# Reordering the kernel's opening: first modulation rows, norm spread, rope angle tables and the first low-part weight split across engines

A Trainium2 kernel in raw Bass, reviewed for correctness before it was run.

## The reference

~~~python
import jax, jax.numpy as jnp
from jax import lax
import numpy as np
D_MODEL = 1024
BATCH = 1
SEQ = 1024
DEPTH = 2
CHUNK = 64
N_MIXERS = 3
HEAD_DIM = 64
ROPE_THETA = 10000.0
NORM_EPS = 1e-6
SWA_HEADS = D_MODEL // HEAD_DIM
SWA_KV_HEADS = SWA_HEADS // 8
SWA_GROUP = SWA_HEADS // SWA_KV_HEADS
SWA_WINDOW = 128
SWA_WINDOW_CHUNKS = SWA_WINDOW // CHUNK
SWA_KEYS = SWA_WINDOW_CHUNKS * CHUNK
SWA_Q_WIDTH = SWA_HEADS * HEAD_DIM
SWA_KV_WIDTH = SWA_KV_HEADS * HEAD_DIM
GMLP_BLOCK = 128
GMLP_WIDTH = 2 * D_MODEL
GMLP_GROUPS = 8
GMLP_GROUP_WIDTH = GMLP_WIDTH // GMLP_GROUPS
SB_HEADS = D_MODEL // HEAD_DIM
SB_BLOCK = 128
MLP_HIDDEN = 4 * D_MODEL
N_SWA_LAYERS = (DEPTH + N_MIXERS - 1) // N_MIXERS
N_GMLP_LAYERS = (DEPTH + N_MIXERS - 2) // N_MIXERS
N_SB_LAYERS = (DEPTH + N_MIXERS - 3) // N_MIXERS
MAX_POS_OFFSET = 4096
kernel_name = 'hybrid_chunk_causal_swa_gmlp_stickbreaking_trunk'
def rms_norm(x, gain):
    xf = x.astype(jnp.float32)
    y = xf * lax.rsqrt(jnp.mean(xf * xf, axis=-1, keepdims=True) + NORM_EPS)
    return (y * gain.astype(jnp.float32)).astype(x.dtype)
def layer_norm(x, gain):
    xf = x.astype(jnp.float32)
    mu = jnp.mean(xf, axis=-1, keepdims=True)
    var = jnp.mean(jnp.square(xf - mu), axis=-1, keepdims=True)
    return ((xf - mu) * lax.rsqrt(var + NORM_EPS) * gain.astype(jnp.float32)).astype(x.dtype)
def rope(x, positions):
    d = x.shape[-1]
    inv_freq = ROPE_THETA ** (-jnp.arange(0, d, 2, dtype=jnp.float32) / d)
    ang = positions.astype(jnp.float32)[..., None] * inv_freq
    cos = jnp.cos(ang)[:, :, None, :]
    sin = jnp.sin(ang)[:, :, None, :]
    xf = x.astype(jnp.float32)
    x1, x2 = jnp.split(xf, 2, axis=-1)
    out = jnp.concatenate([x1 * cos - x2 * sin, x2 * cos + x1 * sin], axis=-1)
    return out.astype(x.dtype)
def swa_sink_attention(h, positions, w_qkv, q_gain, k_gain, sinks, w_o):
    B, S, _ = h.shape
    n_chunks = S // CHUNK
    q, k, v = jnp.split(h @ w_qkv, [SWA_Q_WIDTH, SWA_Q_WIDTH + SWA_KV_WIDTH], axis=-1)
    q = q.reshape(B, S, SWA_HEADS, HEAD_DIM)
    k = k.reshape(B, S, SWA_KV_HEADS, HEAD_DIM)
    v = v.reshape(B, S, SWA_KV_HEADS, HEAD_DIM)
    q = rope(rms_norm(q, q_gain), positions)
    k = rope(rms_norm(k, k_gain), positions)
    q = q.reshape(B, n_chunks, CHUNK, SWA_KV_HEADS, SWA_GROUP, HEAD_DIM)
    k = k.reshape(B, n_chunks, CHUNK, SWA_KV_HEADS, HEAD_DIM)
    v = v.reshape(B, n_chunks, CHUNK, SWA_KV_HEADS, HEAD_DIM)
    def shift(t, lag):
        if lag == 0:
            return t
        return jnp.pad(t, ((0, 0), (lag, 0), (0, 0), (0, 0), (0, 0)))[:, :n_chunks]
    lags = range(SWA_WINDOW_CHUNKS - 1, -1, -1)
    kk = jnp.concatenate([shift(k, j) for j in lags], axis=2)
    vv = jnp.concatenate([shift(v, j) for j in lags], axis=2)
    key_lag = (SWA_WINDOW_CHUNKS - 1) - jnp.arange(SWA_KEYS) // CHUNK
    valid = (jnp.arange(n_chunks)[:, None] - key_lag[None, :]) >= 0
    scores = jnp.einsum('bnqhgd,bnkhd->bnhgqk', q, kk).astype(jnp.float32) * (HEAD_DIM ** -0.5)
    scores = jnp.where(valid[None, :, None, None, None, :], scores, -jnp.inf)
    sink = sinks.astype(jnp.float32).reshape(SWA_KV_HEADS, SWA_GROUP)[None, None, :, :, None, None]
    m = jnp.maximum(jnp.max(scores, axis=-1, keepdims=True), sink)
    p = jnp.exp(scores - m)
    probs = p / (jnp.sum(p, axis=-1, keepdims=True) + jnp.exp(sink - m))
    o = jnp.einsum('bnhgqk,bnkhd->bnqhgd', probs.astype(vv.dtype), vv)
    return o.reshape(B, S, SWA_Q_WIDTH) @ w_o
def gmlp_spatial_gating(h, w_uv, v_gain, w_s, s_bias, w_o):
    B, S, _ = h.shape
    n_blocks = S // GMLP_BLOCK
    uv = jax.nn.gelu(h @ w_uv, approximate=False)
    u, v = jnp.split(uv, 2, axis=-1)
    v = layer_norm(v, v_gain)
    v = v.reshape(B, n_blocks, GMLP_BLOCK, GMLP_GROUPS, GMLP_GROUP_WIDTH)
    chunk_of = jnp.arange(GMLP_BLOCK) // CHUNK
    mask = chunk_of[None, :] <= chunk_of[:, None]
    w = jnp.where(mask[None], w_s, 0).astype(v.dtype)
    s = jnp.einsum('gij,bnjgc->bnigc', w, v) + s_bias.T[None, None, :, :, None].astype(v.dtype)
    return (u * s.reshape(B, S, GMLP_WIDTH)) @ w_o
def stick_breaking_attention(h, w_qkv, w_o):
    B, S, _ = h.shape
    q, k, v = jnp.split(h @ w_qkv, 3, axis=-1)
    q = q.reshape(B, S, SB_HEADS, HEAD_DIM)
    k = k.reshape(B, S, SB_HEADS, HEAD_DIM)
    v = v.reshape(B, S, SB_HEADS, HEAD_DIM)
    outs = []
    for n in range(S // SB_BLOCK):
        q0 = n * SB_BLOCK
        kl = q0 + SB_BLOCK
        z = jnp.einsum('bqhd,bkhd->bhqk', q[:, q0:kl], k[:, :kl]).astype(jnp.float32) * (HEAD_DIM ** -0.5)
        t_q = q0 + jnp.arange(SB_BLOCK)
        t_k = jnp.arange(kl)
        causal = t_k[None, :] < t_q[:, None]
        log_keep = jnp.where(causal, -jax.nn.softplus(z), 0.0)
        later = lax.cumsum(log_keep, axis=3, reverse=True) - log_keep
        a = jnp.where(causal, jnp.exp(jax.nn.log_sigmoid(z) + later), 0.0)
        outs.append(jnp.einsum('bhqk,bkhd->bqhd', a.astype(v.dtype), v[:, :kl]))
    o = jnp.concatenate(outs, axis=1).reshape(B, S, SB_HEADS * HEAD_DIM)
    return o @ w_o
def squared_relu_mlp(h, w1, w2):
    return jnp.square(jax.nn.relu(h @ w1)) @ w2
def setup_inputs(seed: int = 0) -> dict:
    key = jax.random.key(seed)
    ks = jax.random.split(key, 24)
    nrm = jax.random.normal
    f32 = jnp.float32
    D = D_MODEL
    x = nrm(ks[0], (BATCH, SEQ, D), f32)
    c = nrm(ks[1], (BATCH, D), f32)
    offsets = jax.random.randint(ks[2], (BATCH, 1), 0, MAX_POS_OFFSET, dtype=jnp.int32)
    positions = offsets + jnp.arange(SEQ, dtype=jnp.int32)[None, :]
    norm1_gain = 1.0 + 0.02 * nrm(ks[3], (DEPTH, D), f32)
    norm2_gain = 1.0 + 0.02 * nrm(ks[4], (DEPTH, D), f32)
    mod_w = nrm(ks[5], (DEPTH, D, 6 * D), f32) * (0.5 * D ** -0.5)
    mod_b = 0.02 * nrm(ks[6], (DEPTH, 6 * D), f32)
    swa_w_qkv = nrm(ks[7], (N_SWA_LAYERS, D, SWA_Q_WIDTH + 2 * SWA_KV_WIDTH), f32) * D ** -0.5
    swa_q_gain = 1.0 + 0.02 * nrm(ks[8], (N_SWA_LAYERS, HEAD_DIM), f32)
    swa_k_gain = 1.0 + 0.02 * nrm(ks[9], (N_SWA_LAYERS, HEAD_DIM), f32)
    swa_sinks = 0.5 * nrm(ks[10], (N_SWA_LAYERS, SWA_HEADS), f32)
    swa_w_o = nrm(ks[11], (N_SWA_LAYERS, SWA_Q_WIDTH, D), f32) * SWA_Q_WIDTH ** -0.5
    gmlp_w_uv = nrm(ks[12], (N_GMLP_LAYERS, D, 2 * GMLP_WIDTH), f32) * D ** -0.5
    gmlp_v_gain = 1.0 + 0.02 * nrm(ks[13], (N_GMLP_LAYERS, GMLP_WIDTH), f32)
    gmlp_w_s = nrm(ks[14], (N_GMLP_LAYERS, GMLP_GROUPS, GMLP_BLOCK, GMLP_BLOCK), f32) * GMLP_BLOCK ** -0.5
    gmlp_s_bias = 1.0 + 0.1 * nrm(ks[15], (N_GMLP_LAYERS, GMLP_GROUPS, GMLP_BLOCK), f32)
    gmlp_w_o = nrm(ks[16], (N_GMLP_LAYERS, GMLP_WIDTH, D), f32) * GMLP_WIDTH ** -0.5
    sb_w_qkv = nrm(ks[17], (N_SB_LAYERS, D, 3 * SB_HEADS * HEAD_DIM), f32) * D ** -0.5
    sb_w_o = nrm(ks[18], (N_SB_LAYERS, SB_HEADS * HEAD_DIM, D), f32) * (SB_HEADS * HEAD_DIM) ** -0.5
    mlp_w1 = nrm(ks[19], (DEPTH, D, MLP_HIDDEN), f32) * D ** -0.5
    mlp_w2 = nrm(ks[20], (DEPTH, MLP_HIDDEN, D), f32) * MLP_HIDDEN ** -0.5
    return {'x': x, 'c': c, 'positions': positions,
            'norm1_gain': norm1_gain, 'norm2_gain': norm2_gain, 'mod_w': mod_w, 'mod_b': mod_b,
            'swa_w_qkv': swa_w_qkv, 'swa_q_gain': swa_q_gain, 'swa_k_gain': swa_k_gain,
            'swa_sinks': swa_sinks, 'swa_w_o': swa_w_o,
            'gmlp_w_uv': gmlp_w_uv, 'gmlp_v_gain': gmlp_v_gain, 'gmlp_w_s': gmlp_w_s,
            'gmlp_s_bias': gmlp_s_bias, 'gmlp_w_o': gmlp_w_o,
            'sb_w_qkv': sb_w_qkv, 'sb_w_o': sb_w_o,
            'mlp_w1': mlp_w1, 'mlp_w2': mlp_w2}
def reference(x, c, positions, norm1_gain, norm2_gain, mod_w, mod_b,
              swa_w_qkv, swa_q_gain, swa_k_gain, swa_sinks, swa_w_o,
              gmlp_w_uv, gmlp_v_gain, gmlp_w_s, gmlp_s_bias, gmlp_w_o,
              sb_w_qkv, sb_w_o, mlp_w1, mlp_w2):
    cond = jax.nn.silu(c)
    for i in range(DEPTH):
        mod = (cond @ mod_w[i] + mod_b[i])[:, None, :]
        shift1, scale1, gate1, shift2, scale2, gate2 = jnp.split(mod, 6, axis=-1)
        h = rms_norm(x, norm1_gain[i]) * (1 + scale1) + shift1
        kind, slot = i % N_MIXERS, i // N_MIXERS
        if kind == 0:
            y = swa_sink_attention(h, positions, swa_w_qkv[slot], swa_q_gain[slot],
                                   swa_k_gain[slot], swa_sinks[slot], swa_w_o[slot])
        elif kind == 1:
            y = gmlp_spatial_gating(h, gmlp_w_uv[slot], gmlp_v_gain[slot], gmlp_w_s[slot],
                                    gmlp_s_bias[slot], gmlp_w_o[slot])
        else:
            y = stick_breaking_attention(h, sb_w_qkv[slot], sb_w_o[slot])
        x = x + gate1 * y
        h = rms_norm(x, norm2_gain[i]) * (1 + scale2) + shift2
        x = x + gate2 * squared_relu_mlp(h, mlp_w1[i], mlp_w2[i])
    return x
_drawn_inputs = setup_inputs
def setup_inputs(seed=0):
    import zlib
    import numpy as np
    out = dict(_drawn_inputs(seed))
    spreads = {}
    factors = {'norm1_gain': 8.0,
     'norm2_gain': 4.695,
     'swa_q_gain': 8.0,
     'swa_k_gain': 8.0,
     'swa_sinks': 8.0,
     'gmlp_v_gain': 8.0,
     'gmlp_s_bias': 2.919}
    for name, (base, spread) in spreads.items():
        noise = np.random.default_rng([zlib.crc32(name.encode()), seed]).standard_normal(out[name].shape)
        drawn = base * np.exp(spread * noise) if base else spread * noise
        out[name] = __import__('jax').numpy.asarray(drawn.astype(out[name].dtype))
    for name, factor in factors.items():
        out[name] = (out[name] * factor).astype(out[name].dtype)
    return out
~~~

## The kernel before

This version passed the check below.

Parts that the change does not touch are left out, as marked.

~~~python
import concourse.bass as bass
from concourse import mybir
from contextlib import ExitStack
D = 1024
S = 1024
P = 128
KC = D // P
HALF = 512
HEADS, KV, HD = 16, 2, 64
GROUP = HEADS // KV
CHUNK = 64
NCH = S // CHUNK
PAD = CHUNK
HIDDEN = 4 * D
MLP_GROUPS = HIDDEN // D
GWIDTH = 2 * D
VCH = GWIDTH // P
EPS = 1e-6
MAGIC = 12582912.0
TWO_PI_1 = 6.28125
TWO_PI_2 = 0.0019350051879882812
TWO_PI_3 = 3.019915981956753e-07
PI = 3.1415925
TWO_PI = 6.283185307179586
LAG = 3
ROWS_BY_TENSOR = 1
U_K, U_Q, U_V = 0, 1, KC + 1
Q_ORDER = (0, 2, 1, 3)
STEPS = 2 * NCH
QSLOTS = 6
U_WO = KC + 2
PLAIN_PAIRS = 2
MLP_UNITS = 2 * PLAIN_PAIRS + KC
U_FAST = [U_WO + 2 * KC + (MLP_UNITS + KC) * layer for layer in range(3)]
W_FIRST = U_FAST[0] - KC
W_GV = W_FIRST + 2 * KC * MLP_GROUPS
W_GU = W_GV + VCH
W_SECOND = W_GU + 4 * KC
PRODUCTS = 7
DOWN_PAIRS = KC // 2
BANK = (0, 1, 0, 1, 0, 2, 0)
FRESH = (0, 1, 5)
WRITES = ((0, 0), (1, 1), (0, 1), (0, 1), (1, 1), (0, 0), (1, 0))
AFTER = {3: 3, 4: 2, 5: 1}
U_SECOND = U_WO + KC
SCALED = ((0, 1), (2, 3), (4,), (5, 6), (7,), (8, 9), (), ())
LATE_ROWS = ((0, 0, 1, 2, 1, 2, 2), (0, 0, 1, 0, 1, 1, 2, 1, 2))
LATE_ORDER = (0, 1, 2, 3, 4, 5, 6, 7, 14, 15, 8, 9, 10, 11, 12, 13)
HIGHS = tuple(tuple(k for k in ks if k < KC) for ks in SCALED)
O_B11, O_T1, O_T2, O_B22, O_T3, O_B21, O_T4, O_B12 = range(8)
BLOCKS = (O_B12, O_B22, O_B11, O_B21)
OUTPUTS = 7
QUADS = 4
POOL_LOWS = 3
UP_PAIRS = MLP_GROUPS * QUADS
FAST_UP = UP_PAIRS - PLAIN_PAIRS
DOWN_GROUPS = (MLP_GROUPS - 1, 1, MLP_GROUPS)
FIRST_OUT = (0, VCH // 2, 0)
OUT_BLOCKS = 4
ALL_PAIRS = tuple(FAST_UP + g * DOWN_PAIRS for g in DOWN_GROUPS)
A11, A12, A21, A22 = range(4)
S_1, S_2, S_4, S_3 = range(4)
SUM_OF = {S_3: 1, S_1: 2, S_2: 3, S_4: 4}
COUPLE_SUM = {S_1: 0, S_2: 2, S_4: 4, S_3: 6}
COUPLE_PLACE = {S_1: 0, S_2: 2, S_4: 0, S_3: 2}
ROWS_AT = (3, 4, 6, 7, 9, 10, 12, 13)
V_FAST = VCH // 2 - PLAIN_PAIRS
V_ROWS = ((0, 1, 1, 0, 2, 2, 2), (1, 2, 1, 2, 2, 0, 0), (0, 1, 1, 1, 2, 2, 2),
          (1, 1, 1, 2, 2, 0, 0), (0, 1, 1, 1, 2, 2, 2), (1, 1, 1, 2, 2, 0, 0))
COLUMNS_AFTER = ((1, 6), (3, 6), (5, 6))
GATE_ROWS = (9, 11, 13, 14, 15, 16, 18, 20)
TURNS_AFTER = ((0, 5), (0, 6), (1, 1), (1, 2))
BLENDS = ((4, 5, 7, 8), (3, 4, 6, 7)) + 6 * ((2, 3, 5, 6),)
GATED = (0, 1, 2, 4, 3, 5, 7, 6)
GO_ORDER = (0, 2, 4, 6, 1, 3, 5, 7)
CLOSE = {O_B11: 0, O_B21: 1, O_B12: 2, O_B22: 3}
BEFORE = {2: 0, 3: 1, 4: 2, 6: 4}
PLACED = ((0, 0, 0), (1, 0, 0), (1, 4, 1), (0, 4, 1), (1, 0, 1), (0, 4, 0), (1, 4, 0))
PREPARED = {1: 1, 2: 2, 4: 3, 6: 4}
SHIFT1, SCALE1, GATE1, SHIFT2, SCALE2, GATE2 = range(6)
PARTS = 12
def build(nc, x_in, c_in, pos_in, weights, mod_w, cols, mats, ws_in, bias_in, q_dram, v_dram, out):
    f32, f32r, i32 = mybir.dt.float32, mybir.dt.float32r, mybir.dt.int32
    ALU = mybir.AluOpType
    ACT = mybir.ActivationFunctionType
    X = mybir.AxisListType.X
    ctx = ExitStack()
    with ctx:
        def sb(name, shape, dt=f32, where=ctx):
            return where.enter_context(nc.sbuf_tensor(name, shape, dt))
        def sem(name):
            return ctx.enter_context(nc.semaphore(name))
# ... lines 93 to 142 left out
        hid_dram = [nc.dram_tensor(f"hid_dram{i}", (UP_PAIRS, OUTPUTS + 1, P, HALF), f32, kind="Internal").ap() for i in range(3)]
        pp = [ctx.enter_context(nc.psum_tensor(f"pp{i}", [P, S], f32)) for i in range(4)]
# ... lines 145 to 148 left out
        qgain_a, qgain_b = qgain[:, 0:1], qgain[:, 1:2]
        inv_freq = colt[:, o + 3:o + 4]
        eps = colt[:, o + 4:o + 5]
        vgain0 = o + 5
        sink0 = vgain0 + VCH
        sel_q = colt[:, sink0 + 8:sink0 + 12]
        sel_k = colt[:, sink0 + 12:sink0 + 14]
        raw_in = [sem("raw_in0"), sem("raw_in1")]
        hi_done, lo_done = sem("hi_done"), sem("lo_done")
        gemm = sem("gemm")
        evac = [sem("evac0"), sem("evac1")]
        c_ld, const_in = sem("c_ld"), sem("const_in")
        x_ld = [sem(f"x_ld{i}") for i in range(4)]
        mf_in = [sem(f"mf_in{i}") for i in range(2 * KC)]
        pos_s, pos_f, pos_b = sem("pos_s"), sem("pos_f"), sem("pos_b")
        first_used, row_cols, inv_done = sem("first_used"), sem("row_cols"), sem("inv_done")
        dv = sem("dv")
        cexp, angle, trig = sem("cexp"), sem("angle"), sem("trig")
        mt_in = [sem("mt_in0"), sem("mt_in1")]
        mt_used = sem("mt_used")
        mf_used = sem("mf_used")
        mod_mm, mod_done = sem("mod_mm"), sem("mod_done")
        sq_done, ss_done = sem("sq_done"), sem("ss_done")
        ss_mm, sd_done, rs_done = sem("ss_mm"), sem("sd_done"), sem("rs_done")
        rb_done, bc_done = sem("rb_done"), sem("bc_done")
        t_done, nh_done, h_done = sem("t_done"), sem("nh_done"), sem("h_done")
        q_sq, q_sum, q_ss, q_sd = sem("q_sq"), sem("q_sum"), sem("q_ss"), sem("q_sd")
# ... lines 176 to 207 left out
        RING_MLP, RING_GV = 2 * KC, 4 * KC
# ... lines 209 to 428 left out
        def _(sp):
# ... lines 430 to 432 left out
            sp.dma_start(ident[:, :], mats[:, 0, :]).then_inc(const_in, 16)
            sp.dma_start(qa[0:1, 0, :].bitcast(i32), pos_in[0:1, :]).then_inc(pos_s, 16)
            for i in range(4):
                sp.dma_start(x[:, 2 * i:2 * i + 2, :], x_in[:, 2 * i:2 * i + 2, :]).then_inc(x_ld[i], 16)
# ... lines 437 to 440 left out
            def load_block(pair, s, skip=0):
                sp.wait_ge(lo_done, pair * 2 + (s - 1))
                sp.dma_start(w_raw[:, s, :, :], weights[pair * 2 + (s + skip)]).then_inc(raw_in[s], 16)
            def load_blocks(first, last, skip):
# ... lines 445 to 447 left out
            def load_fast(L):
# ... lines 449 to 513 left out
                for pair in range(PLAIN_PAIRS):
                    for s in range(2):
                        sp.wait_ge(lo_done, 2 * (L.first + pair) + s - 1)
                        sp.dma_start(w_raw[:, s, :, :], weights[L.up_row(pair, s)]).then_inc(raw_in[s], 16)
                sp.wait_ge(lo_done, 2 * (L.first + PLAIN_PAIRS) - 1)
                load_quad(0, A11)
                load_quad(0, A12)
                sp.wait_ge(lo_done, 2 * (L.first + PLAIN_PAIRS))
                load_quad(0, A21)
                load_quad(0, A22)
# ... lines 524 to 615 left out
                        sp.dma_start(out[2 * q + m, :, columns_of(half)], x[:, 2 * q + m, columns_of(half)]).then_inc(saved, 16)
            sp.wait_ge(saved, 16 * 2 * KC)
        @block.gpsimd
        def _(pool):
            def split_lo(pair, s):
                pool.wait_ge(hi_done, pair * 2 + (s + 1))
                nc.gpsimd.tensor_tensor(out=w_lo[:, s, :, :], in0=w_raw[:, s, :, :],
                                        in1=w_hi[:, s, :, :].bitcast(f32), op=ALU.subtract).then_inc(lo_done, 1)
            nc.gpsimd.memset(kf[:, 0:PAD], 0.0).then_inc(pads, 1)
            nc.gpsimd.memset(vt[:, 0:PAD], 0.0).then_inc(v_pad, 1)
            pool.wait_ge(pads, 1)
            pool.wait_ge(v_pad, 1)
            with pool.Fori(1, U_WO // 2) as pair:
                for s in range(2):
                    split_lo(pair, s)
            split_lo(U_WO // 2, 0)
            def normalise(t, b):
                pool.wait_ge(p_sum, t + 1)
                nc.gpsimd.tensor_tensor(out=pr[:, b, :, 0:P], in0=pr[:, b, :, 0:P],
                                        in1=small[:, b, 3, :].unsqueeze(2).to_broadcast([P, 4, P]),
                                        op=ALU.mult).then_inc(p_norm, 1)
            with pool.Fori(0, NCH // 2) as m:
                for b in range(4):
                    normalise(m * 4 + b, b)
            split_lo(U_WO // 2, 1)
            def fast_weights(L):
                def sum_of(n, r):
# ... lines 643 to 694 left out
                pool.wait_ge(hi_done, 2 * L.first + 3)
                second_low(1).then_inc(lo_done, 1)
                split_lo(L.first + 1, 1)
                for r in (S_3, S_1, S_2, S_4):
# ... lines 699 to 740 left out
            def split_units(first, last):
                pool.wait_ge(lo_done, first * 2)
                with pool.Fori(first, last) as pair:
                    for s in range(2):
                        split_lo(pair, s)
            split_units(U_WO // 2 + 1, U_SECOND // 2 + 1)
            for L in fast:
                pool.wait_ge(lo_done, 2 * L.first + 2)
                fast_weights(L)
                if L.closes:
                    split_units(L.first + PLAIN_PAIRS, L.first + PLAIN_PAIRS + DOWN_PAIRS + 1)
        @block.scalar
        def _(act):
# ... lines 754 to 766 left out
            def deviations(n, half):
                act.wait_ge(ss_mm, 2 * n + half + 1)
                nc.scalar.activation(root[:, 4 * half:4 * half + 4], pp[2][:, HALF * half:HALF * half + 4], ACT.Sqrt,
                                     bias=eps, scale=1.0 / D).then_inc(sd_done, 1)
            def norm(n):
                act.wait_ge(mod_done, 3 * n + 2)
# ... lines 773 to 777 left out
            def closing(pair0, n):
# ... lines 779 to 785 left out
                def high(k, s, half):
                    act.wait_ge(t_done, k + split_count(n, half, 0))
                    scaled = tmp[:, s, columns_of(half)]
                    if n:
                        scaled = g_f[:, bass.ds(k, 1), columns_of(half)].rearrange("p a s -> p (a s)")
                    nc.scalar.activation(h_hi[:, bass.ds(k, 1), columns_of(half)].rearrange("p a s -> p (a s)"),
                                         scaled, ACT.Identity,
                                         bias=mod[:, 3 * n, bass.ds(k, 1)]).then_inc(nh_done, 1)
                with act.Fori(0, KC // 2) as i:
# ... lines 795 to 799 left out
                    for k in HIGHS[u]:
                        high(k, k % 2, 0)
                deviations(n, 1)
                with act.Fori(0, KC // 2) as i:
                    for s in range(2):
                        high(i * 2 + s, s, 1)
            act.wait_ge(c_ld, 16)
            nc.scalar.activation(cond[:, 1, :], cond[:, 0, :], ACT.Exp, scale=-1.0).then_inc(cexp, 1)
            for k in range(KC):
                if k % 2 == 0:
                    act.wait_ge(x_ld[k // 2], 16)
                nc.scalar.activation(square_tile(k), x[:, k, :], ACT.Square).then_inc(sq_done, 1)
            act.wait_ge(angle, 1)
            nc.scalar.activation(cos[:, :], cos[:, :], ACT.Sin).then_inc(trig, 1)
            nc.scalar.activation(sin[:, :], sin[:, :], ACT.Sin).then_inc(trig, 1)
            act.wait_ge(const_in, 48)
            nc.scalar.activation(root[:, 0:1], eps, ACT.Sqrt)
            act.wait_ge(ss_done, KC)
            for half in range(2):
                nc.scalar.activation(tmp[0:1, 1, columns_of(half)], pp[0][0:1, columns_of(half)], ACT.Sqrt,
                                     bias=eps[0:1, :], scale=1.0 / D).then_inc(sd_done, 1)
            for half in range(2):
                act.wait_ge(inv_done, half + 1)
                nc.scalar.activation(mod_t[:, 0, columns_of(half)].rearrange("p (b m) -> p b m", m=P),
                                     inv[:, 4 * half:4 * half + 4].unsqueeze(2).to_broadcast([P, 4, P]),
                                     ACT.Copy).then_inc(rb_done, 1)
            split_hi(0, 0)
            split_hi(0, 1)
            norm(0)
            def head_roots(c, heads):
                act.wait_ge(q_ss, c + 1)
                nc.scalar.activation(root[:, 0:heads * KC], pp[2][:, 0:heads * KC], ACT.Sqrt,
                                     bias=eps, scale=1.0 / HD).then_inc(q_sd, 1)
                act.wait_ge(q_rc, c + 1)
                spread = tmp[:, 1, :].rearrange("p (b r h d) -> p b r h d", b=KC, h=heads, d=HD // 2)
# ... lines 835 to 846 left out
                act.wait_ge(evac[1], j + 1)
                nc.scalar.activation(tmp[:, 0, :], qa[:, 1 - j % 2, :], ACT.Square).then_inc(q_sq, 1)
            load_mod(0, 0)
            load_mod(1, 1)
            act.wait_ge(gemm, U_K + 1)
            nc.scalar.activation(tmp[:, 0, :], pp[0][:, :], ACT.Square).then_inc(q_sq, 1)
            nc.scalar.activation(qa[:, 0, :], pp[0][:, :], ACT.Copy, scale=kgain).then_inc(evac[0], 1)
            split_hi(1, 0)
            act.wait_ge(evac[0], 1)
            act.dma_start(qb[0:64, 0, :], qa[64:128, 0, :]).then_inc(k_swap, 16)
            act.dma_start(qb[64:128, 0, :], qa[0:64, 0, :]).then_inc(k_swap, 16)
            first_copy(0)
            head_roots(0, KV)
            load_mod(2, 0)
            load_mod(3, 1)
            first_square(0)
            for j in range(4):
                slot = 1 - j % 2
                act.wait_ge(gemm, U_Q + 2 * j + 2)
                nc.scalar.activation(qb[:, slot, :], pp[0][:, :], ACT.Copy).then_inc(evac[0], 1)
                act.wait_ge(q_bc, j + 1)
                act.wait_ge(evac[0], j + 2)
                nc.scalar.activation(tmp[:, 1, :], qb[:, slot, :], ACT.Square).then_inc(q_sq, 1)
                split_hi(j + 2, 0)
                if j == 0:
# ... lines 872 to 932 left out
            def fast_mlp(L):
# ... lines 934 to 1052 left out
                def gate_inputs(n, t):
# ... lines 1054 to 1056 left out
                    for half in range(2):
                        if (n, t) == (V_FAST, 5 - 3 * half):
                            act.wait_ge(v_aggr, 2 - half)
                            nc.scalar.activation(vscale[:, 0, 4 * half:4 * half + 4], vmean[:, 4 * half:4 * half + 4, 1], ACT.Sqrt,
                                                 bias=eps).then_inc(v_sd, 1)
                            nc.scalar.activation(root[:, 0:1], root[:, 0:1], ACT.Gelu)
                    for k in blends_at(n, t, 1):
# ... lines 1064 to 1206 left out
        def _(dve):
            chain = [0]
            def own(ins):
                chain[0] += 1
                ins.then_inc(dv, 1)
                dve.wait_ge(dv, chain[0])
            V = nc.vector
            def scale_add(tile, k, counter):
                V.scalar_tensor_tensor(out=mod_acc[:, :], in0=tile, scalar=cond[:, 2, bass.ds(k, 1)],
                                       in1=mod_acc[:, :], op0=ALU.mult, op1=ALU.add).then_inc(counter, 1)
            def mod_step(q, k, slot, loads, tile=None):
                dve.wait_ge(mt_in[slot], loads * 16)
# ... lines 1219 to 1242 left out
            def closing(pair0, n, gate, late=False, first=None):
                def residual_half(i, s, half):
# ... lines 1245 to 1247 left out
                    V.scalar_tensor_tensor(out=xn, in0=pp[s][:, columns_of(half)], scalar=mod[:, gate, bass.ds(i * 2 + s, 1)],
                                           in1=xn, op0=ALU.mult, op1=ALU.add).then_inc(evac[s], 1)
                def add_half(i, s, half):
                    before = i * 2 + (squares(n, half) - KC + s)
                    dve.wait_ge(sq_done, before + 1)
                    dve.wait_ge(ss_done, before)
                    V.tensor_tensor(out=sumsq[:, columns_of(half)], in0=sumsq[:, columns_of(half)],
                                    in1=tmp[:, s, columns_of(half)], op=ALU.add).then_inc(ss_done, 1)
                def split_lo(u):
                    seq = pair0 * 2 + KC + u + 2
                    dve.wait_ge(hi_done, seq + 1)
                    dve.wait_ge(lo_done, seq)
                    V.tensor_tensor(out=w_lo[:, u % 2, :, :], in0=w_raw[:, u % 2, :, :],
                                    in1=w_hi[:, u % 2, :, :].bitcast(f32), op=ALU.subtract).then_inc(lo_done, 1)
                def done(i, s, half):
                    residual_half(i, s, half)
# ... lines 1264 to 1272 left out
                def scaled_tile(k, s, half):
                    if n:
                        return g_f[:, bass.ds(k, 1), columns_of(half)].rearrange("p a s -> p (a s)")
                    return tmp[:, s, columns_of(half)]
                def scaled(k, s, half):
                    V.scalar_tensor_tensor(out=scaled_tile(k, s, half),
                                           in0=x[:, bass.ds(k, 1), columns_of(half)].rearrange("p a s -> p (a s)"),
                                           scalar=amp[:, n, bass.ds(k, 1)], in1=pp[2][:, columns_of(half)],
                                           op0=ALU.mult, op1=ALU.mult).then_inc(t_done, 1)
                def low(k, s, half):
                    dve.wait_ge(nh_done, k + split_count(n, half, 0))
# ... lines 1284 to 1305 left out
                for u in range(KC):
# ... lines 1307 to 1310 left out
                    if u == 0:
                        dve.wait_ge(bc_done, 2 * n + 1)
                    for k in SCALED[u]:
                        if k >= 2:
# ... lines 1315 to 1323 left out
                if late:
                    late_rows(LATE_ROWS[1][KC])
                dve.wait_ge(bc_done, 2 * n + 2)
                scaled(0, 0, 1)
                scaled(1, 1, 1)
                with dve.Fori(0, KC // 2 - 1) as i:
                    for s in range(2):
                        low(i * 2 + s, s, 1)
                        scaled(i * 2 + (s + 2), s, 1)
                low(KC - 2, 0, 1)
                low(KC - 1, 1, 1)
                if late:
                    mod_part(5, pp[1])
            own(V.memset(inv[:, :], 0.0))
            dve.wait_ge(cexp, 1)
            own(V.tensor_scalar(cond[:, 1, :], cond[:, 1, :], 1.0, None, ALU.add))
            own(V.reciprocal(cond[:, 1, :], cond[:, 1, :]))
            own(V.tensor_tensor(out=cond[:, 2, :], in0=cond[:, 0, :], in1=cond[:, 1, :], op=ALU.mult))
            dve.wait_ge(pos_s, 16)
            V.tensor_copy(qa[0:1, 1, :], qa[0:1, 0, :].bitcast(i32)).then_inc(pos_f, 1)
            dve.wait_ge(const_in, 48)
            own(V.tensor_scalar(qgain[:, :], colt[:, o:o + 2], HD ** -0.5, None, ALU.mult))
            dve.wait_ge(pos_b, 1)
            own(V.tensor_scalar(sin[:, :], pp[1][:, :], inv_freq, None, ALU.mult))
            own(V.tensor_scalar(cos[:, :], sin[:, :], 1.0 / TWO_PI, MAGIC, ALU.mult, ALU.add))
            own(V.tensor_scalar(cos[:, :], cos[:, :], MAGIC, None, ALU.subtract))
            for part in (TWO_PI_1, TWO_PI_2, TWO_PI_3):
                own(V.scalar_tensor_tensor(out=sin[:, :], in0=cos[:, :], scalar=-part, in1=sin[:, :],
                                           op0=ALU.mult, op1=ALU.add))
            own(V.tensor_scalar(sin[:, :], sin[:, :], -PI, PI, ALU.max, ALU.min))
            own(V.scalar_tensor_tensor(out=cos[:, :], in0=sin[:, :], scalar=-1.0, in1=sin[:, :],
                                       op0=ALU.mult, op1=ALU.max))
            V.tensor_scalar(cos[:, :], cos[:, :], -1.0, PI / 2, ALU.mult, ALU.add).then_inc(angle, 1)
            def first_row(q, n):
                acc = mod_acc[:, :] if q < KC else qa[:, 0, :]
                k = q % KC
                dve.wait_ge(mf_in[q], 16)
                if n:
                    dve.wait_ge(first_used, n)
                if q in (0, KC + ROWS_BY_TENSOR):
                    V.tensor_scalar(acc, mod_first[:, q, :], cond[:, 2, k:k + 1], None, ALU.mult).then_inc(first_used, 1)
                else:
                    V.scalar_tensor_tensor(out=acc, in0=mod_first[:, q, :], scalar=cond[:, 2, k:k + 1],
                                           in1=acc, op0=ALU.mult, op1=ALU.add).then_inc(first_used, 1)
            def first_part(count, part, bias_row):
                dve.wait_ge(mod_mm, count)
                V.tensor_reduce(out=col_sum[:, :], in_=pp[3][:, :].rearrange("p (k c) -> p k c", c=P), axis=X,
                                op=ALU.add).then_inc(col_summed, 1)
                dve.wait_ge(col_summed, count)
                V.tensor_tensor(out=mod[:, part, :], in0=col_sum[:, :], in1=bias_row, op=ALU.add).then_inc(mod_done, 1)
            def first_low(s):
                dve.wait_ge(hi_done, s + 1)
                V.tensor_tensor(out=w_lo[:, s, :, :], in0=w_raw[:, s, :, :],
                                in1=w_hi[:, s, :, :].bitcast(f32), op=ALU.subtract).then_inc(lo_done, 1)
            def scaled(k, s):
                if not static(k) or k >= 2:
                    dve.wait_ge(h_done, k - 1)
                V.scalar_tensor_tensor(out=tmp[:, s, :], in0=x[:, bass.ds(k, 1), :].rearrange("p a s -> p (a s)"),
                                       scalar=amp[:, 0, bass.ds(k, 1)], in1=pp[2][:, :],
                                       op0=ALU.mult, op1=ALU.mult).then_inc(t_done, 1)
            def low(k, s):
                dve.wait_ge(nh_done, k + 1)
                V.scalar_tensor_tensor(out=h_lo[:, bass.ds(k, 1), :].rearrange("p a s -> p (a s)"),
                                       in0=tmp[:, s, :], scalar=mod[:, 0, bass.ds(k, 1)],
                                       in1=h_hi[:, bass.ds(k, 1), :].rearrange("p a s -> p (a s)").bitcast(f32),
                                       op0=ALU.add, op1=ALU.subtract).then_inc(h_done, 1)
            for q in range(KC):
                first_row(q, q)
            rows = [KC + ROWS_BY_TENSOR + i for i in range(KC - ROWS_BY_TENSOR)]
            first_row(rows[0], KC)
            first_row(rows[1], KC + 1)
            for half in range(2):
                dve.wait_ge(ss_mm, half + 1)
                V.reciprocal(inv[:, 4 * half:4 * half + 4], pp[2][:, HALF * half:HALF * half + 4]).then_inc(inv_done, 1)
            first_row(rows[2], KC + 2)
            first_row(rows[3], KC + 3)
            first_part(1, SCALE1, mod_b(SCALE1))
            dve.wait_ge(mod_done, 1)
            own(V.scalar_tensor_tensor(out=amp[:, 0, :], in0=mod[:, SCALE1, :], scalar=1.0, in1=ngain(0),
                                       op0=ALU.add, op1=ALU.mult))
            first_row(rows[4], KC + 4)
            first_row(rows[5], KC + 5)
            dve.wait_ge(row_cols, 1)
            own(V.tensor_tensor(out=shift_b[:, :], in0=pp[1][:, 0:KC], in1=mod_b(SHIFT1), op=ALU.add))
            first_row(rows[6], KC + 6)
            dve.wait_ge(bc_done, 2)
            scaled(0, 0)
            scaled(1, 1)
            first_part(2, SHIFT1, shift_b[:, :])
            first_low(0)
            dve.wait_ge(mod_done, 2)
            low(0, 0)
            scaled(2, 0)
            low(1, 1)
            first_low(1)
            scaled(3, 1)
            with dve.Fori(1, KC // 2 - 1) as i:
                for s in range(2):
                    low(i * 2 + s, s)
                    scaled(i * 2 + (s + 2), s)
            low(KC - 2, 0)
            low(KC - 1, 1)
            V.memset(mod_acc[:, :], 0.0).then_inc(acc_zero, 1)
            dve.wait_ge(acc_zero, 1)
            mod_q = [0]
            def mods(count):
                for _ in range(count):
                    q = mod_q[0]
                    mod_step(q, q % KC, q % 2, q // 2 + 1)
                    mod_q[0] += 1
            def head_reciprocals(c, heads):
                dve.wait_ge(q_sd, c + 1)
                V.reciprocal(inv[:, 0:heads * KC], root[:, 0:heads * KC]).then_inc(q_rc, 1)
            head_reciprocals(0, KV)
            mods(2)
            dve.wait_ge(trig, 2)
            dve.wait_ge(k_swap, 32)
            own(V.tensor_tensor(out=oa[:, 0, :], in0=qa[:, 0, :], in1=cos[:, :], op=ALU.mult))
            own(V.tensor_tensor(out=qb[:, 0, :], in0=qb[:, 0, :], in1=sin[:, :], op=ALU.mult))
            for r, op in ((slice(0, 64), ALU.subtract), (slice(64, 128), ALU.add)):
                own(V.tensor_tensor(out=oa[r, 0, :], in0=oa[r, 0, :], in1=qb[r, 0, :], op=op))
            dve.wait_ge(q_bc, 1)
            V.tensor_tensor(out=oa[:, 0, :], in0=oa[:, 0, :], in1=pp[2][:, :], op=ALU.mult).then_inc(k_roped, 2)
            def sinks(t):
                V.tensor_copy(score_tile(t)[:, :, :, P:P + 1], sink_columns(0)).then_inc(sinks_in, 1)
            def normed(j, parts=(oa, ob)):
                dve.wait_ge(q_turned, j + 1)
                dve.wait_ge(q_bc, j + 2)
                for part in parts:
                    V.tensor_tensor(out=part[:, 1 - j % 2, :], in0=part[:, 1 - j % 2, :], in1=pp[2][:, :],
                                    op=ALU.mult).then_inc(q_cs, 1)
            for j in range(4):
                slot = 1 - j % 2
# ... lines 1457 to 1493 left out
            def maxima(t):
# ... lines 1495 to 1504 left out
                V.tensor_reduce(out=small[:, b, 0, :].rearrange("p (a b) -> p a b", a=2), in_=sc[:, :, :, lo:], axis=X,
                                op=ALU.max, negate=True).then_inc(p_max, 1)
            def probs_copy(t):
                dve.wait_ge(p_tr, t + 1)
# ... lines 1509 to 1528 left out
            def fast_mlp(L):
# ... lines 1530 to 1562 left out
                def squared(j, o, src, by):
                    V.scalar_tensor_tensor(out=L.output(j, o), in0=src, scalar=0.0, in1=by, op0=ALU.max, op1=ALU.mult).then_inc(u_quad, 1)
                def output_diff(j, o, a, b):
                    V.tensor_tensor(out=L.output(j, o), in0=L.output(j, a), in1=L.output(j, b), op=ALU.subtract).then_inc(u_diff, 1)
# ... lines 1567 to 1654 left out
                def down_step(n, t):
# ... lines 1656 to 1661 left out
                    V.scalar_tensor_tensor(out=xn, in0=L.product_banks(n)[BANK[t]],
                                           scalar=mod[:, L.gate, 2 * q + m:2 * q + m + 1],
                                           in1=xn, op0=ALU.mult, op1=ALU.add).then_inc(x_ev, 1)
                    if 1 <= t <= 4:
                        weight_low(n, t + 2)
# ... lines 1667 to 1712 left out
                def gate_row(k):
                    dve.wait_ge(mt_in[k % 2], 16 * (RING_GV // 2 + k // 2) + 16)
                    if k == 0:
                        V.tensor_scalar(mod_acc[:, :], tmp[:, 0, :], cond[:, 2, 0:1], None, ALU.mult).then_inc(mt_used, 1)
                        return
                    dve.wait_ge(mt_used, RING_GV + 6 * KC + k)
# ... lines 1719 to 1727 left out
                def use_row(r):
# ... lines 1729 to 1731 left out
                    if r % 16 < 2:
                        V.tensor_scalar(part, v_row[r % 4], cond[:, 2, k:k + 1], None, ALU.mult).then_inc(mt_used, 1)
                        return
                    dve.wait_ge(mt_used, RING_GV + r - 1)
                    V.scalar_tensor_tensor(out=part, in0=v_row[r % 4], scalar=cond[:, 2, k:k + 1], in1=part,
                                           op0=ALU.mult, op1=ALU.add).then_inc(mt_used, 1)
                def rows_part(i):
                    part = 2 * QUADS + i
# ... lines 1740 to 1770 left out
                def scale(k):
# ... lines 1772 to 1774 left out
                    V.scalar_tensor_tensor(out=s, in0=s, scalar=colt[:, vgain0 + c:vgain0 + c + 1],
                                           in1=biases[k // 4 % 2].unsqueeze(1).to_broadcast([P, 4, P]),
                                           op0=ALU.mult, op1=ALU.add).then_inc(s_gain, 1)
                def gate(k):
                    i, q = k // 4, k % 4
# ... lines 1780 to 1782 left out
                    block = L.output(j, BLOCKS[q])
                    V.tensor_tensor(out=block, in0=mixed(k), in1=block, op=ALU.mult).then_inc(u_quad, 1)
                    if L.summed(j):
                        if q == 1:
# ... lines 1787 to 1802 left out
                def u_step(n):
                    for t in range(PRODUCTS):
# ... lines 1805 to 1808 left out
                        for half in range(2):
# ... lines 1810 to 1814 left out
                            if (n, t) == (V_FAST, 6 - 3 * half):
                                dve.wait_ge(v_sd, 2 - half)
                                own(V.reciprocal(vscale[:, 0, 4 * half:4 * half + 4], vscale[:, 0, 4 * half:4 * half + 4]))
                                V.scalar_tensor_tensor(out=vscale[:, 1, 4 * half:4 * half + 4], in0=vmean[:, 4 * half:4 * half + 4, 0],
                                                       scalar=-1.0, in1=vscale[:, 0, 4 * half:4 * half + 4],
                                                       op0=ALU.mult, op1=ALU.mult).then_inc(v_sc, 1)
                        gate_slot(n, t)
                        if t == 0:
# ... lines 1823 to 1874 left out
        def _(pe):
            T = nc.tensor
            def ready(pair, s):
                pe.wait_ge(lo_done, pair * 2 + (s + 1))
                if not static(pair) or pair:
                    pe.wait_ge(evac[s], pair)
# ... lines 1881 to 1945 left out
            def opening_pair(pair, n, tiles=(None, None)):
                for s in range(2):
                    if tiles[0] is None:
                        ready(pair, s)
                    else:
                        pe.wait_ge(lo_done, pair * 2 + (s + 1))
                        if s == 1:
                            pe.wait_ge(evac[0], pair)
# ... lines 1954 to 1991 left out
            def token_squares(n, half):
# ... lines 1993 to 1997 left out
                last.then_inc(ss_mm, 1)
            def spread_norm(n, half):
                pe.wait_ge(rb_done, 2 * n + half + 1)
                for b in range(4 * half, 4 * half + 4):
                    last = T.transpose(pp[2][:, P * b:P * b + P], mod_t[:, 0, P * b:P * b + P], ident[:, :])
                last.then_inc(bc_done, 1)
            pe.wait_ge(const_in, 48)
            pe.wait_ge(pos_f, 1)
            for half in range(2):
                last = T.matmul(pp[1][:, columns_of(half)], ones[0:1, :], qa[0:1, 1, columns_of(half)],
                                start=True, stop=True)
            last.then_inc(pos_b, 1)
            for k in range(KC):
                pe.wait_ge(sq_done, k + 1)
                for half in range(2):
                    last = T.matmul(pp[0][:, columns_of(half)], ones[:, :], square_tile(k)[:, columns_of(half)],
                                    start=k == 0, stop=k == KC - 1)
                last.then_inc(ss_done, 1)
            for half in range(2):
                pe.wait_ge(sd_done, half + 1)
                for b in range(4):
                    at = HALF * half + P * b
                    last = T.matmul(pp[2][:, HALF * half + b:HALF * half + b + 1], tmp[0:1, 1, at:at + P], ones[0:1, 0:1],
                                    start=True, stop=True)
                last.then_inc(ss_mm, 1)
            mod_columns(0, first_used, KC)
            pe.wait_ge(angle, 1)
            for k in range(ROWS_BY_TENSOR):
                pe.wait_ge(mf_in[KC + k], 16)
            for b in range(KC):
                for k in range(ROWS_BY_TENSOR):
                    last = T.matmul(pp[1][:, b:b + 1], mod_first[:, KC + k, P * b:P * b + P], cond[:, 2, k:k + 1],
                                    start=k == 0, stop=k == ROWS_BY_TENSOR - 1)
            last.then_inc(row_cols, 1)
            for half in range(2):
                spread_norm(0, half)
            mod_columns(1, first_used, 2 * KC - ROWS_BY_TENSOR, qa[:, 0, :])
            def head_squares(c):
                if c == 0:
                    pe.wait_ge(q_sq, 1)
                else:
                    pe.wait_ge(q_sum, c)
                if c == 1:
                    pe.wait_ge(k_roped, 2)
                elif c:
                    pe.wait_ge(q_cs, 2 * (c - 1))
                token_sums(*((4, sel_q) if c else (KV, sel_k)), q_ss)
            def head_spread(c):
# ... lines 2046 to 2132 left out
            def fast_mlp(L):
                def turn(k):
                    j, turned = k // 4, k % 4
                    pe.wait_ge(v_gelu, max(4 * j + 2 + turned // 2 * 2, 4))
                    if k >= 2:
                        pe.wait_ge(v_copied, k - 1)
# ... lines 2139 to 2154 left out
                def plain_unit(pair, s, tile, turns=()):
                    if s == 0:
                        pe.wait_ge(half_low, L.layer + 1)
                    else:
                        pe.wait_ge(lo_done, 2 * pair + s + 1)
                    for k in range(KC):
                        if (s, k) == (0, QUADS):
                            pe.wait_ge(lo_done, 2 * pair + 1)
                        last = products(s, k, h_hi, h_lo, tile=tile)
                        if k in (2, 5):
# ... lines 2165 to 2253 left out
def kernel(x, c, positions, norm1_gain, norm2_gain, mod_w, mod_b, swa_w_qkv, swa_q_gain, swa_k_gain,
# ... lines 2255 to 2287 left out
    cols = np.concatenate(
        [columns(g) for g in (f["n1"][0], f["n2"][0], f["n1"][1], f["n2"][1])]
        + [columns(f["mb"].reshape(-1))]
        + [a[:, None] for a in (half[0], half[1], kgain, np.tile(freq, 4), np.full(P, EPS, np.float32))]
# ... lines 2292 to 2307 left out
    dram = {k: nc.dram_tensor(k, a.shape, mybir.dt.from_np(a.dtype), kind="ExternalInput").ap() for k, a in arrays.items()}
    q_dram = nc.dram_tensor("q_dram", (NCH, KV, HD, GROUP, CHUNK), mybir.dt.float32, kind="Internal").ap()
    v_dram = nc.dram_tensor("v_dram", (VCH, P, S), mybir.dt.float32, kind="Internal").ap()
    out = nc.dram_tensor("out", (KC, P, S), mybir.dt.float32, kind="ExternalOutput").ap()
# ... lines 2312 to 2315 left out
~~~

## The change

The change shortens the path from the inputs to the first normalised activations. Two rows of the shift modulation now go through the tensor engine instead of one, the norm broadcast runs before them, and the first low-part weight split moves from the vector engine to the pool engine. The last steps of the rope angle reduction and both `Sin` activations move behind the first normalisation, just ahead of where the K rope needs them. A new semaphore `pos_used` releases the PSUM tile of positions as soon as it has been read, and a one-column `Sqrt` reloads the table after `Sin`.

~~~diff
--- before.py
+++ after.py
@@ -22,9 +22,9 @@
 TWO_PI_3 = 3.019915981956753e-07
 PI = 3.1415925
 TWO_PI = 6.283185307179586
 LAG = 3
-ROWS_BY_TENSOR = 1
+ROWS_BY_TENSOR = 2
 U_K, U_Q, U_V = 0, 1, KC + 1
 Q_ORDER = (0, 2, 1, 3)
 STEPS = 2 * NCH
 QSLOTS = 6
@@ -159,9 +159,9 @@
         evac = [sem("evac0"), sem("evac1")]
         c_ld, const_in = sem("c_ld"), sem("const_in")
         x_ld = [sem(f"x_ld{i}") for i in range(4)]
         mf_in = [sem(f"mf_in{i}") for i in range(2 * KC)]
-        pos_s, pos_f, pos_b = sem("pos_s"), sem("pos_f"), sem("pos_b")
+        pos_s, pos_f, pos_b, pos_used = sem("pos_s"), sem("pos_f"), sem("pos_b"), sem("pos_used")
         first_used, row_cols, inv_done = sem("first_used"), sem("row_cols"), sem("inv_done")
         dv = sem("dv")
         cexp, angle, trig = sem("cexp"), sem("angle"), sem("trig")
         mt_in = [sem("mt_in0"), sem("mt_in1")]
@@ -624,8 +624,9 @@
             nc.gpsimd.memset(kf[:, 0:PAD], 0.0).then_inc(pads, 1)
             nc.gpsimd.memset(vt[:, 0:PAD], 0.0).then_inc(v_pad, 1)
             pool.wait_ge(pads, 1)
             pool.wait_ge(v_pad, 1)
+            split_lo(0, 0)
             with pool.Fori(1, U_WO // 2) as pair:
                 for s in range(2):
                     split_lo(pair, s)
             split_lo(U_WO // 2, 0)
@@ -808,11 +809,8 @@
             for k in range(KC):
                 if k % 2 == 0:
                     act.wait_ge(x_ld[k // 2], 16)
                 nc.scalar.activation(square_tile(k), x[:, k, :], ACT.Square).then_inc(sq_done, 1)
-            act.wait_ge(angle, 1)
-            nc.scalar.activation(cos[:, :], cos[:, :], ACT.Sin).then_inc(trig, 1)
-            nc.scalar.activation(sin[:, :], sin[:, :], ACT.Sin).then_inc(trig, 1)
             act.wait_ge(const_in, 48)
             nc.scalar.activation(root[:, 0:1], eps, ACT.Sqrt)
             act.wait_ge(ss_done, KC)
             for half in range(2):
@@ -855,8 +853,12 @@
             act.wait_ge(evac[0], 1)
             act.dma_start(qb[0:64, 0, :], qa[64:128, 0, :]).then_inc(k_swap, 16)
             act.dma_start(qb[64:128, 0, :], qa[0:64, 0, :]).then_inc(k_swap, 16)
             first_copy(0)
+            act.wait_ge(angle, 1)
+            nc.scalar.activation(cos[:, :], cos[:, :], ACT.Sin).then_inc(trig, 1)
+            nc.scalar.activation(sin[:, :], sin[:, :], ACT.Sin).then_inc(trig, 1)
+            nc.scalar.activation(root[:, 0:1], eps, ACT.Sqrt)
             head_roots(0, KV)
             load_mod(2, 0)
             load_mod(3, 1)
             first_square(0)
@@ -1343,18 +1345,15 @@
             V.tensor_copy(qa[0:1, 1, :], qa[0:1, 0, :].bitcast(i32)).then_inc(pos_f, 1)
             dve.wait_ge(const_in, 48)
             own(V.tensor_scalar(qgain[:, :], colt[:, o:o + 2], HD ** -0.5, None, ALU.mult))
             dve.wait_ge(pos_b, 1)
-            own(V.tensor_scalar(sin[:, :], pp[1][:, :], inv_freq, None, ALU.mult))
+            V.tensor_scalar(sin[:, :], pp[1][:, :], inv_freq, None, ALU.mult).then_inc(pos_used, 1)
+            dve.wait_ge(pos_used, 1)
             own(V.tensor_scalar(cos[:, :], sin[:, :], 1.0 / TWO_PI, MAGIC, ALU.mult, ALU.add))
             own(V.tensor_scalar(cos[:, :], cos[:, :], MAGIC, None, ALU.subtract))
             for part in (TWO_PI_1, TWO_PI_2, TWO_PI_3):
                 own(V.scalar_tensor_tensor(out=sin[:, :], in0=cos[:, :], scalar=-part, in1=sin[:, :],
                                            op0=ALU.mult, op1=ALU.add))
-            own(V.tensor_scalar(sin[:, :], sin[:, :], -PI, PI, ALU.max, ALU.min))
-            own(V.scalar_tensor_tensor(out=cos[:, :], in0=sin[:, :], scalar=-1.0, in1=sin[:, :],
-                                       op0=ALU.mult, op1=ALU.max))
-            V.tensor_scalar(cos[:, :], cos[:, :], -1.0, PI / 2, ALU.mult, ALU.add).then_inc(angle, 1)
             def first_row(q, n):
                 acc = mod_acc[:, :] if q < KC else qa[:, 0, :]
                 k = q % KC
                 dve.wait_ge(mf_in[q], 16)
@@ -1389,33 +1388,28 @@
                                        op0=ALU.add, op1=ALU.subtract).then_inc(h_done, 1)
             for q in range(KC):
                 first_row(q, q)
             rows = [KC + ROWS_BY_TENSOR + i for i in range(KC - ROWS_BY_TENSOR)]
-            first_row(rows[0], KC)
-            first_row(rows[1], KC + 1)
             for half in range(2):
                 dve.wait_ge(ss_mm, half + 1)
                 V.reciprocal(inv[:, 4 * half:4 * half + 4], pp[2][:, HALF * half:HALF * half + 4]).then_inc(inv_done, 1)
-            first_row(rows[2], KC + 2)
-            first_row(rows[3], KC + 3)
             first_part(1, SCALE1, mod_b(SCALE1))
             dve.wait_ge(mod_done, 1)
             own(V.scalar_tensor_tensor(out=amp[:, 0, :], in0=mod[:, SCALE1, :], scalar=1.0, in1=ngain(0),
                                        op0=ALU.add, op1=ALU.mult))
-            first_row(rows[4], KC + 4)
-            first_row(rows[5], KC + 5)
+            for i, q in enumerate(rows):
+                first_row(q, KC + i)
+            dve.wait_ge(bc_done, 2)
+            scaled(0, 0)
             dve.wait_ge(row_cols, 1)
             own(V.tensor_tensor(out=shift_b[:, :], in0=pp[1][:, 0:KC], in1=mod_b(SHIFT1), op=ALU.add))
-            first_row(rows[6], KC + 6)
-            dve.wait_ge(bc_done, 2)
-            scaled(0, 0)
+            first_part(2, SHIFT1, shift_b[:, :])
             scaled(1, 1)
-            first_part(2, SHIFT1, shift_b[:, :])
-            first_low(0)
             dve.wait_ge(mod_done, 2)
             low(0, 0)
             scaled(2, 0)
             low(1, 1)
+            dve.wait_ge(lo_done, 1)
             first_low(1)
             scaled(3, 1)
             with dve.Fori(1, KC // 2 - 1) as i:
                 for s in range(2):
@@ -1423,8 +1417,12 @@
                     scaled(i * 2 + (s + 2), s)
             low(KC - 2, 0)
             low(KC - 1, 1)
             V.memset(mod_acc[:, :], 0.0).then_inc(acc_zero, 1)
+            own(V.tensor_scalar(sin[:, :], sin[:, :], -PI, PI, ALU.max, ALU.min))
+            own(V.scalar_tensor_tensor(out=cos[:, :], in0=sin[:, :], scalar=-1.0, in1=sin[:, :],
+                                       op0=ALU.mult, op1=ALU.max))
+            V.tensor_scalar(cos[:, :], cos[:, :], -1.0, PI / 2, ALU.mult, ALU.add).then_inc(angle, 1)
             dve.wait_ge(acc_zero, 1)
             mod_q = [0]
             def mods(count):
                 for _ in range(count):
@@ -2020,18 +2018,18 @@
                     last = T.matmul(pp[2][:, HALF * half + b:HALF * half + b + 1], tmp[0:1, 1, at:at + P], ones[0:1, 0:1],
                                     start=True, stop=True)
                 last.then_inc(ss_mm, 1)
             mod_columns(0, first_used, KC)
-            pe.wait_ge(angle, 1)
+            for half in range(2):
+                spread_norm(0, half)
+            pe.wait_ge(pos_used, 1)
             for k in range(ROWS_BY_TENSOR):
                 pe.wait_ge(mf_in[KC + k], 16)
             for b in range(KC):
                 for k in range(ROWS_BY_TENSOR):
                     last = T.matmul(pp[1][:, b:b + 1], mod_first[:, KC + k, P * b:P * b + P], cond[:, 2, k:k + 1],
                                     start=k == 0, stop=k == ROWS_BY_TENSOR - 1)
             last.then_inc(row_cols, 1)
-            for half in range(2):
-                spread_norm(0, half)
             mod_columns(1, first_used, 2 * KC - ROWS_BY_TENSOR, qa[:, 0, :])
             def head_squares(c):
                 if c == 0:
                     pe.wait_ge(q_sq, 1)
~~~

## The check

The check is the build for the chip, then a run in the instruction-level simulator with its race detector on. The run must end, and the outputs must be finite and agree with the reference within bounds. The ways it can end:

A. it passes
B. a data race: two accesses to the same memory (SBUF, PSUM or DRAM) that nothing orders, a PSUM bank conflict among them
C. a semaphore race: a wait that different increments can meet, or an increment or clear that is not ordered with a wait and can change what the wait sees
D. deadlock or hang: instructions wait on each other for ever, whether the build finds the cycle, the simulator stops, or the run times out
E. NaN or inf turns up in an output or on the way
F. wrong values: finite, but they differ from the reference by more than the check allows
G. a read of memory that was never written or still holds another tile's data, or an access out of bounds
H. the build refuses the kernel: no space, an operand or instruction that the hardware rules do not allow, or a check of the builder such as low-precision accumulation
I. the chip stops the program with an error

## The review, before the run

**`lo_done`, now incremented by two engines at the start.** Pool's `split_lo(0, 0)` waits for `hi_done` 1 and raises `lo_done` to 1. The vector engine runs `dve.wait_ge(lo_done, 1)` before `first_low(1)`, which raises it to 2. The third increment, again Pool's, needs `hi_done` 3, which comes from `split_hi(1, 0)`. That follows `act.wait_ge(gemm, U_K + 1)`, so it follows the `low` steps issued after `first_low(1)`. The values 1, 2, 3 have one order. The SP reload of `w_raw[:, 0]` waits for `lo_done` 1, which follows both ACT's read (through `hi_done`) and pool's read.

**Early write of `w_lo[:, 0]`.** `split_hi(0, 0)` follows ACT's waits on `inv_done`, so the square sums are already consumed. The allocation lines are not shown. An overlay of `w_lo` on later `mod_first` rows would break this, but it is unlikely because `w_hi` is already written this early.

**`pp[1]`.** PE writes the positions and DVE reads them with `.then_inc(pos_used, 1)`. PE waits for `pos_used` 1 before the `row_cols` matmuls, and DVE reads columns 0:8 after `row_cols`. `cond[:, 2]` is completed by `own` before `pos_used`. Each column is a closed two-matmul group, so the next column's start flag loses nothing.

**Row counts.** `rows` is KC+2 to KC+7, six rows. The first overwrites `qa[:, 0, :]`, because `KC + ROWS_BY_TENSOR` is 10. `first_used` reaches 8 + 6 = 14, and PE waits for 2*8 − 2 = 14. Rows 8 and 9 are covered by the two `mf_in[KC + k]` waits. All six rows follow `first_part(1, ...)`, so `pp[3]` has been read before `mod_columns(1, ...)` rewrites it.

**`pp[2]`.** `spread_norm` still waits for `rb_done`, which follows the reciprocal of that half. The halves are separate banks. Moving it before `row_cols` makes no cycle: `rb_done` needs only `inv_done`, and the reciprocals come before the DVE waits on `bc_done` and `row_cols`.

**`tmp`, `mod`, `amp`.** `scaled(0, 0)` needs `amp` (completed by `own`) and `bc_done` 2. `low(0, 0)` follows `mod_done` 2 and `nh_done` 1. ACT's norm also needs `mod_done` 2, which DVE reaches without waiting for ACT's norm.

**Angles.** The first `sin` write is followed by a wait on `pos_used`, so the next read is safe. The deferred clamp and fold use `own`, and `angle` fires after them. ACT waits for `angle` before both `Sin` calls. DVE issues the angle work before `head_reciprocals(0, KV)`, which waits on ACT, so there is no deadlock. The K rope still waits for `trig` 2. ACT's lost early `angle` wait also covered `qgain`; `inv_done` now covers it, since `qgain` was completed by `own` before the reciprocals.

**Least trusted place.** The new `nc.scalar.activation(root[:, 0:1], eps, ACT.Sqrt)` has no increment. `head_roots(0, KV)` then rewrites `root[:, 0:16]` after `q_ss` 1, and that count derives from an ACT instruction before the dummy. This write-after-write rests on ACT's program order alone. The earlier dummy had a semaphore round trip before the next write of `root`. Elsewhere the code waits even for a same-engine overwrite (`dve.wait_ge(h_done, k - 1)`), so a strict detector might object. ACT is a strict FIFO, the final value comes from the later instruction, and DVE reads only after `q_sd`. An in-order treatment accepts it.

**Build and numerics.** One more semaphore is used. The total is not visible, but 256 exist. The arithmetic is the same apart from one row's sum moving to fp32 matmul.

Chances: A 69%, B 18%, C 3%, D 3%, E 1%, F 2%, G 1%, H 3%, I 0%.

Forecast: A.

## The result

The version failed with a data race.

~~~text
RaceCondition: Single-core race (core 0)
WRITE(root) without proper synchronization with prior op WRITE(root) which is Activation instruction #36, but this WRITE is only synchronized with Activation instructions through #29.
Prior Instruction I-3501 : ACT Activation out=[dt.float32@root_set:[[32, 128], [1, 1]]] in=[dt.float32@colt_set+132:[[163, 128], [1, 1]], 0, 1, 0] func=ActivationFunctionType.Sqrt 
Current Instruction I-3503 : ACT Activation wait:S[q_ss]>=1 out=[dt.float32@root_set:[[32, 128], [1, 16]]] in=[dt.float32@pp2_set:[[1024, 128], [1, 16]], dt.float32@colt_set+132:[[163, 128], [1, 1]], 0.015625, 0] func=ActivationFunctionType.Sqrt  update:S[q_sd]++1
~~~

## The repair

A later version passed the same check. Against the failing version:

~~~diff
--- before.py
+++ after.py
@@ -851,19 +851,19 @@
             nc.scalar.activation(qa[:, 0, :], pp[0][:, :], ACT.Copy, scale=kgain).then_inc(evac[0], 1)
             split_hi(1, 0)
             act.wait_ge(evac[0], 1)
             act.dma_start(qb[0:64, 0, :], qa[64:128, 0, :]).then_inc(k_swap, 16)
             act.dma_start(qb[64:128, 0, :], qa[0:64, 0, :]).then_inc(k_swap, 16)
             first_copy(0)
             act.wait_ge(angle, 1)
             nc.scalar.activation(cos[:, :], cos[:, :], ACT.Sin).then_inc(trig, 1)
             nc.scalar.activation(sin[:, :], sin[:, :], ACT.Sin).then_inc(trig, 1)
-            nc.scalar.activation(root[:, 0:1], eps, ACT.Sqrt)
+            nc.scalar.activation(root[:, 4 * KC - 1:], eps, ACT.Sqrt)
             head_roots(0, KV)
             load_mod(2, 0)
             load_mod(3, 1)
             first_square(0)
             for j in range(4):
                 slot = 1 - j % 2
                 act.wait_ge(gemm, U_Q + 2 * j + 2)
                 nc.scalar.activation(qb[:, slot, :], pp[0][:, :], ACT.Copy).then_inc(evac[0], 1)
                 act.wait_ge(q_bc, j + 1)
~~~

## Why

**The fault.** The change puts a table-reloading activation right after the two moved `Sin` calls:

`nc.scalar.activation(root[:, 0:1], eps, ACT.Sqrt)`

It has no `then_inc`. The next call, `head_roots(0, KV)`, does `act.wait_ge(q_ss, c + 1)` with `c` = 0. It then writes `root[:, 0:heads * KC]`, which is `root[:, 0:16]` because `KV` is 2 and `KC` is 8. Both write column 0 of `root`.

The tool's two instructions match these lines. The prior one is a `Sqrt` of one column from `colt_set`. The current one waits for `S[q_ss]>=1`, writes 16 columns from `pp2_set` with scale 0.015625 (1/64, the `1.0 / HD`), and updates `q_sd`.

**Why the wait does not order them.** `q_ss` reaches 1 through this chain:

1. ACT issues `ACT.Square` of `pp[0]` into `tmp[:, 0, :]`, with `.then_inc(q_sq, 1)`.
2. PE in `head_squares(0)` runs `pe.wait_ge(q_sq, 1)` and the token sums that raise `q_ss`.
3. ACT in `head_roots(0, KV)` waits for `q_ss` 1.

The square in step 1 stands in ACT's program before `first_copy(0)`, the two `Sin` calls and the new `Sqrt`. So `q_ss` 1 can be true before the dummy has run, and it proves nothing about the dummy. ACT's own `act.wait_ge(evac[0], 1)` reaches only the K copy, which is also earlier. `act.wait_ge(angle, 1)` waits for DVE work and precedes the dummy. The message says the same: the write is ordered after ACT instructions through #29, and the dummy is #36. Only ACT's issue order stands between the two writes, and the detector does not count that.

The older dummy near ACT's start is written the same way, yet it passed. Many ACT instructions with increments follow it, among them the K square behind `q_ss` 1, so the first `head_roots` was already ordered after it. The new dummy lies behind the last increment that `q_ss` 1 can reflect.

**The repair.** Its one changed line is

`nc.scalar.activation(root[:, 4 * KC - 1:], eps, ACT.Sqrt)`

`4 * KC - 1` is 31, and the message prints a row length of 32 for `root_set`, so this writes only column 31. `head_roots(0, KV)` writes columns 0 to 15. The two no longer share bytes, so the reported race is gone rather than hidden. The instruction is still a `Sqrt` between `Sin` and the real roots, so it still serves to bring that function's table in. Its result is not used: the K reciprocal reads `root[:, 0:heads * KC]`, again columns 0 to 15.

Column 31 can be overwritten by a later `head_roots` with four heads, which writes 32 columns. ACT reaches that call after `act.wait_ge(q_rc, c + 1)` in `head_roots(0, KV)`. There `q_rc` 1 comes from the K reciprocal, which waits for `q_sd` 1, and `q_sd` 1 comes from the write that follows the dummy in ACT's order. The later call is therefore ordered after the dummy, and the repaired version passing agrees.

**What has nothing to do with it.** `ROWS_BY_TENSOR = 2`, `pos_used`, the moved `spread_norm`, pool's `split_lo(0, 0)` and the reordered DVE rows all remain in the version that passed. The moved `Sin` calls matter only because they brought the new dummy with them.

**Not settled.** Which ACT instruction is #29 cannot be counted out, because the bodies of `split_hi` and `first_copy` are left out. `split_hi(1, 0)`, which stands before `first_copy(0)` and the dummy in ACT's order, fits the argument.

## On a chip

Probably only the checker objects: both writes come from ACT in program order, the dummy's value is never wanted, and DVE's K reciprocal reads `root` after `q_sd` from the second write. The Trainium skill's page on PSUM calls the ScalarE queue strict FIFO, which points to the later write landing last. The measured same-engine hazards on the VectorE page are reads after writes, so the landing order of two ScalarE writes with no wait between them is not shown, and nothing was run on a chip.

## The review in hindsight

The review found the exact pair of writes and the exact reason: "that count derives from an ACT instruction before the dummy. This write-after-write rests on ACT's program order alone." It also saw why the earlier dummy was different. It then chose A.

The step that went wrong is "An in-order treatment accepts it." That the race detector treats one engine's instructions as ordered was assumed, and no printed ACT or DVE line supports it.

The printed code points the other way. The helper `own` increments `dv` and makes DVE wait for its own instruction before the next. The new `pos_used` line is followed by `dve.wait_ge(pos_used, 1)` on the engine that raised it. ACT waits for its own copy with `act.wait_ge(evac[0], j + 2)` before squaring `qb`. The review itself cited `dve.wait_ge(h_done, k - 1)`. A kernel that passed while paying for such waits suggests that issue order on those two engines does not count as ordering. The unguarded overlap that the review had found should then have carried the forecast, with B above 18%.

"ACT is a strict FIFO, the final value comes from the later instruction" answers whether the result would be right. The check also asks whether something orders the two accesses.

## What to carry to other kernels

When a dummy instruction is added to load a table, treat its output as a real write: find the next write or read of those bytes and name the semaphore that orders the two. A wait covers no instruction that an engine issues after the last one whose completion feeds the wait, directly or through other engines, so an instruction inserted after that point is not covered by that wait, even on the same engine. The detector here rejected two writes that only ACT's program order separated; pointing the dummy at a column outside the next write was enough to pass.
